# A change to a kernel

A Trainium2 kernel in Tile for eight cores. Each change is traced through the code before it is run; then its result is given, and at the end why.

## The inputs

From the reference program:

~~~python
D_MODEL = 1024
BATCH = 1
SEQ = 1024
DEPTH = 2
CHUNK = 64
N_AB = (DEPTH + 1) // 2
N_C = DEPTH // 2
RMS_EPS = 1e-6
RG_WIDTH = D_MODEL
RG_BLOCKS = 16
RG_BLOCK = RG_WIDTH // RG_BLOCKS
RG_CONV = 4
RG_C = 8.0
HG_HEADS = 8
HG_DK = D_MODEL // HG_HEADS
HG_DV = D_MODEL // HG_HEADS
HG_KW = HG_HEADS * HG_DK
HG_VW = HG_HEADS * HG_DV
AB_SPLITS = (RG_WIDTH, RG_WIDTH, HG_KW, HG_KW, HG_VW, HG_VW)
AB_IN = sum(AB_SPLITS)
AB_OUT = RG_WIDTH + HG_VW
RW_HEAD = 64
RW_HEADS = D_MODEL // RW_HEAD
RW_WIDTH = RW_HEADS * RW_HEAD
RW_DECAY_LORA = 64
RW_AAA_LORA = 64
RW_GN_EPS = 64e-5
kernel_name = "hybrid_rglru_hgrn2_rwkv7_trunk"
_first_inputs = setup_float32
_narrow_inputs = setup_float32
~~~

The reference program's inputs, by name, type and shape, before any split over the cores:

~~~text
x: bfloat16 [1, 1024, 1024]
pre_norm: bfloat16 [2, 1024]
post_norm: bfloat16 [2, 1024]
ab_w_in: bfloat16 [1, 1024, 6144]
ab_w_out: bfloat16 [1, 2048, 1024]
rg_conv_w: bfloat16 [1, 4, 1024]
rg_conv_b: bfloat16 [1, 1024]
rg_w_a: bfloat16 [1, 16, 64, 64]
rg_b_a: bfloat16 [1, 1024]
rg_w_x: bfloat16 [1, 16, 64, 64]
rg_b_x: bfloat16 [1, 1024]
rg_lambda: bfloat16 [1, 1024]
hg_lower_bounds: bfloat16 [3, 1024]
hg_out_norm: bfloat16 [1, 128]
rw_mu: bfloat16 [1, 6, 1024]
rw_w_in: bfloat16 [1, 4, 1024, 1024]
rw_w_out: bfloat16 [1, 1024, 1024]
rw_w0: bfloat16 [1, 1024]
rw_w1: bfloat16 [1, 1024, 64]
rw_w2: bfloat16 [1, 64, 1024]
rw_a0: bfloat16 [1, 1024]
rw_a1: bfloat16 [1, 1024, 64]
rw_a2: bfloat16 [1, 64, 1024]
rw_k_k: bfloat16 [1, 1024]
rw_k_a: bfloat16 [1, 1024]
rw_r_k: bfloat16 [1, 16, 64]
rw_ln_w: bfloat16 [1, 1024]
rw_ln_b: bfloat16 [1, 1024]
~~~

## The kernel

This version passes the check below. Parts that the changes do not touch are left out, as marked.

~~~python
import math
from contextlib import ExitStack
import numpy as np
import concourse.bass as bass
from concourse import mybir
from concourse.libnrt import PhysicalAddress, get_dma_mask_from_physical, logical_to_physical_core_id
CORES = ("core_a", "core_b", "hbm")
BF = mybir.dt.bfloat16
F32 = mybir.dt.float32
AF = mybir.ActivationFunctionType
OP = mybir.AluOpType
AX = mybir.AxisListType
RG = [list(range(8))]
LN_HALF = math.log(0.5)
DECAY = math.exp(-0.5)
def input_shard_spec():
    ch = CORES
    return {
        "x": (None, ch, None),
        "rg_conv_w": (None, None, ch), "rg_conv_b": (None, ch), "rg_b_a": (None, ch),
        "rg_b_x": (None, ch), "rg_lambda": (None, ch), "hg_lower_bounds": (None, ch),
        "rw_w0": (None, ch), "rw_a0": (None, ch), "rw_k_k": (None, ch), "rw_k_a": (None, ch),
        "rw_ln_w": (None, ch), "rw_ln_b": (None, ch), "rg_w_a": (None, ch, None, None),
        "rg_w_x": (None, ch, None, None), "rw_r_k": (None, ch, None),
        "rw_w2": (None, None, ch), "rw_a2": (None, None, ch),
    }
# ... lines 27 to 44 left out
DBG = None
def phys_of(arm, logical):
    return PhysicalAddress.from_phys(logical_to_physical_core_id(logical, arm.node_id_4, trn_type="TRN2"), node_id=arm.node_id_4)
def send_mask(arm, src, dst):
    return get_dma_mask_from_physical(*(logical_to_physical_core_id(c, arm.node_id_4, trn_type="TRN2") for c in (src, dst)))
def kernel(tc, ins, outs):
    import ml_dtypes
    nc = tc.nc
    bf16 = ml_dtypes.bfloat16
    ve, ac, po, pe, sy = nc.vector, nc.scalar, nc.gpsimd, nc.tensor, nc.sync
    cdram = nc.inline_tensor(consts_np().astype(bf16), name="cpack")
    halo_np = np.zeros((8, 8), np.float32)
    for p in range(1, 8):
        halo_np[p - 1, p] = 1.0
    hdram = nc.inline_tensor(halo_np.astype(bf16), name="halo")
    pid = nc.partition_id()
    ndump = [0]
    st, stb, st1, st2, stp = (ExitStack() for _ in range(5))
    with st:
        P = st.enter_context(tc.sbuf_pool(name="persist", bufs=1))
        st.enter_context(stp)
        st.enter_context(stb)
        st.enter_context(st1)
        st.enter_context(st2)
        PS = stp.enter_context(tc.psum_pool(name="ps", bufs=1))
        WB = stb.enter_context(tc.sbuf_pool(name="weights", bufs=1))
        W = st1.enter_context(tc.sbuf_pool(name="work1", bufs=1, side="right"))
        cnt = [0]
        def T(pool, shape, dt, tag, bufs=1):
            cnt[0] += 1
            return pool.tile(shape, dt, name=f"{tag}_{cnt[0]}", tag=tag, bufs=bufs)
        def PJ():
            return T(PS, [128, 2, 512], F32, "pj", 2)
        def MM(dt=F32):
            return T(PS, [128, 512 if dt == F32 else 1024], dt, "mm", 4)
        def FT(n=1024):
            return T(W, [128, n], F32, "F", 5)
        def BT(n=1024):
            return T(W, [128, n], BF, "B", 9)
        def flat(ps):
            return ps[:].rearrange("p h f -> p (h f)")
        def v3(t, j=128):
            return t[:].rearrange("p (c j) -> p c j", j=j)
        def fl(t):
            return t[:].rearrange("p a b -> p (a b)")
        def dump(ap):
            t = T(P, [128, 1024], BF, "dump", 1)
            ve.tensor_copy(out=t[:], in_=ap)
            sy.dma_start(out=outs[0][0, 128 * ndump[0]:128 * ndump[0] + 128, :], in_=t[:])
            ndump[0] += 1
        EX = {n: T(P, [128, 8, 128], BF, "ex_" + n) for n in ("hr", "orr", "hid", "k", "r", "v", "g", "y")}
        EX["halo"] = T(P, [8, 1024], BF, "ex_halo")
        xT = T(WB, [128, 4, 8, 2, 128], BF, "big0")
        stc = ExitStack()
        st.enter_context(stc)
        cc = stc.enter_context(tc.collective(replica_groups=RG, shared_outs=[t[:] for t in EX.values()] + [xT[:]], sems=len(EX) + 4))
        sem_of = dict(zip(EX, cc.sems))
        def exchange(nm, src, **pat):
            dst = EX[nm]
            n = cc.remote_dma_broadcast_einops(dst[:], src, remote_sem=sem_of[nm], **pat)
            cc.wait_inc(sem_of[nm], n, acquire=[dst[:]])
            return dst
        def gather_x(j, src):
            sem = cc.sems[len(EX) + j]
            n = cc.remote_dma_broadcast_einops(xT[:, j], src, remote_sem=sem, repeat="R p k f -> S p R k f")
            cc.wait_inc(sem, n, acquire=[xT[:, j]])
        def a2a(nm, src):
            return exchange(nm, src[:], rearrange="R p S f -> S p R f")
        sync_dep = mybir.DependencyInfo(mybir.DependencyClass.Sync, mybir.DependencyReason.DATA)
        nosync_dep = mybir.DependencyInfo(mybir.DependencyClass.NoSync, mybir.DependencyReason.DATA)
        paced = []
        def paced_load(dst, src, n):
            k = 8 // n
            for q in range(n):
                d = sy.dma_start(out=dst[:, k * q:k * q + k, :], in_=src[:, k * q:k * q + k, :])
                if len(paced) > 1:
                    tc.add_manual_dep(d.ins, paced[-2].ins.name, sync_dep, reason="bounded prefetch")
                paced.append(d)
        x0 = T(P, [128, 1024], BF, "x0")
        sy.dma_start(out=x0[:], in_=ins["x"][0])
        C = T(P, [128, C_END], BF, "C")
        prow = T(W, [8, 128], BF, "prow")
        sy.dma_start(out=C[:, 0:C_NEG], in_=cdram[:, 0:C_NEG])
        sy.dma_start(out=prow[:], in_=ins["pre_norm"][0].rearrange("(k p) -> k p", p=128))
        wi = T(WB, [128, 8, 6, 128], BF, "big1")
        def load_w(s):
            src = ins["ab_w_in"][0][:, bass.ds(pid * 128 + 1024 * s, 128)].rearrange("(k p) n -> p k n", p=128)
            return sy.dma_start(out=wi[:, :, s, :], in_=src)
        load_w(3)
        load_w(2)
# ... lines 135 to 139 left out
        def small(c0, n, src, t=spb):
            sy.dma_start(out=t[:, c0:c0 + n], in_=src)
        small(S_LB, 3, ins["hg_lower_bounds"].rearrange("j p -> p j"))
        small(S_LAM, 1, ins["rg_lambda"][0].unsqueeze(1))
# ... lines 144 to 154 left out
        ve.memset(wbd[:], 0.0)
        for j, nm in enumerate(("rg_w_a", "rg_w_x")):
            for b in range(2):
                sy.dma_start(out=wbd[64 * b:64 * b + 64, j, 64 * b:64 * b + 64], in_=ins[nm][0, b])
        sy.dma_start(out=C[:, C_NEG:C_END], in_=cdram[:, C_NEG:C_END])
        late = load_w(0)
        load_w(4)
        load_w(1)
        load_w(5)
        wo = [T((P, WB)[i], [128, 8, 1024], BF, f"big{2 + i}") for i in range(2)]
        wosrc = ins["ab_w_out"][0].rearrange("(k p) d -> p k d", p=128)
        paced_load(wo[0], wosrc[:, 0:8, :], 4)
        mrow = T(P, [48, 128], BF, "mrow")
        sy.dma_start(out=mrow[:], in_=ins["rw_mu"][0].rearrange("m (k p) -> (m k) p", p=128))
        rows = T(P, [128, 3, 1024], BF, "rows")
        sy.dma_start(out=rows[:, 0, :], in_=ins["post_norm"][0].partition_broadcast(128))
        sy.dma_start(out=rows[:, 1, :], in_=ins["pre_norm"][1].partition_broadcast(128))
        sy.dma_start(out=rows[:, 2, :], in_=ins["post_norm"][1].partition_broadcast(128))
        lnrows = T(P, [128, 2, 128], BF, "lnrows")
        sy.dma_start(out=lnrows[:, 0, :], in_=ins["rw_ln_w"][0].partition_broadcast(128))
        sy.dma_start(out=lnrows[:, 1, :], in_=ins["rw_ln_b"][0].partition_broadcast(128))
        wl = T(P, [128, 8, 128], BF, "wl")
        sy.dma_start(out=wl[:, :, 0:64], in_=ins["rw_w1"][0].rearrange("(k p) j -> p k j", p=128))
        sy.dma_start(out=wl[:, :, 64:128], in_=ins["rw_a1"][0].rearrange("(k p) j -> p k j", p=128))
        w2 = T(P, [128, 128], BF, "w2")
        sy.dma_start(out=w2[0:64, :], in_=ins["rw_w2"][0])
        sy.dma_start(out=w2[64:128, :], in_=ins["rw_a2"][0])
        hal = T(P, [8, 1], BF, "hal")
        sy.dma_start(out=hal[:], in_=hdram[:, bass.ds(pid, 1)])
        paced_load(wo[1], wosrc[:, 8:16, :], 4)
        wr = {}
        def load_wr(m, tag):
            wr[m] = T(WB, [128, 8, 1024], BF, tag)
            paced_load(wr[m], ins["rw_w_in"][0, m].rearrange("(k p) d -> p k d", p=128), 4)
        load_wr(0, "big4")
# ... lines 190 to 192 left out
        def col(c):
            return sp[:, c:c + 1]
        zt = T(W, [128, 512], BF, "zt")
        po.memset(zt[:], 0.0)
        wu = MM()
        for _ in range(4):
            pe.matmul(wu[:], lhsT=zt[:, 0:128], rhs=zt[:], start=True, stop=True)
        sc = T(P, [128, 64], F32, "sc")
        def D1(c):
            return sc[:, c:c + 1]
        ppre = MM(BF)
        pe.transpose(ppre[:, 0:8], prow[:], C[0:8, C_ID:C_ID + 8])
        ve.tensor_copy(out=sp[:, S_PRE:S_PRE + 8], in_=ppre[:, 0:8])
        one_c, eps6, lnh, eps18, lnhk, gneps = 31, 30, 29, 28, 26, 25
        for c_, v_ in ((eps6, 1e-6), (one_c, 1.0), (lnh, LN_HALF), (eps18, 1e-18), (lnhk, 0.5 * math.log(1e9)), (gneps, 64e-5)):
            po.memset(D1(c_), v_)
        ss = T(W, [128, 4], F32, "ss")
        dg = T(W, [128, 128], BF, "dg")
        man = ExitStack()
        st.enter_context(man)
        man.enter_context(tc.manual_schedule(engines={mybir.EngineType.Activation}))
        def lnexp():
            ac.preload_act_table_set("natural_log_exp_and_others")
        def silutanh():
            ac.preload_act_table_set("silu_and_others")
        lnexp()
        jk0 = BT()
        ac.activation(out=jk0[:, 0:512], in_=x0[:, 0:512], func=AF.Square, accum_out=ss[:, 0:1])
        ve.scalar_tensor_tensor(out=jk0[:, 512:1024], in0=x0[:, 512:1024], scalar=1.0, in1=x0[:, 512:1024], op0=OP.mult, op1=OP.mult,
                                accum_out=ss[:, 1:2])
        ve.tensor_tensor(out=ss[:, 2:3], in0=ss[:, 0:1], in1=ss[:, 1:2], op=OP.add)
        ac.activation(out=ss[:, 2:3], in_=ss[:, 2:3], func=AF.Ln, scale=1.0 / 1024, bias=D1(eps6))
        ac.activation(out=ss[:, 2:3], in_=ss[:, 2:3], func=AF.Exp, scale=-0.5)
        ve.tensor_scalar(out=dg[:], in0=ident, scalar1=ss[:, 2:3], scalar2=None, op0=OP.mult)
# ... lines 227 to 235 left out
        tc.add_manual_dep(late.ins, last.ins.name, sync_dep, reason="x first")
        wu = MM()
        for _ in range(8):
            pe.matmul(wu[:], lhsT=dg[:], rhs=uo[:, 2:4].rearrange("p a b c -> p (a b c)"), start=True, stop=True)
        ve.tensor_copy(out=sp[:, S_CW:S_W0], in_=spb[:, S_CW:S_W0])
        ve.tensor_reduce(out=D1(0), in_=sp[:, S_LB:S_LB + 3], axis=AX.X, op=OP.max)
        ve.tensor_scalar(out=sc[:, 1:4], in0=sp[:, S_LB:S_LB + 3], scalar1=D1(0), scalar2=None, op0=OP.subtract)
        ac.activation(out=sc[:, 1:4], in_=sc[:, 1:4], func=AF.Exp)
        ve.scalar_tensor_tensor(out=D1(9), in0=col(S_LAM), scalar=-1.0, in1=col(S_LAM), op0=OP.mult, op1=OP.max)
        ac.activation(out=D1(9), in_=D1(9), func=AF.Exp, scale=-1.0)
        ac.activation(out=D1(9), in_=D1(9), func=AF.Ln, bias=D1(one_c))
        ve.tensor_reduce(out=D1(4), in_=sc[:, 1:4], axis=AX.X, op=OP.add)
        ve.reciprocal(out=D1(4), in_=D1(4))
        ve.tensor_tensor(out=D1(5), in0=D1(2), in1=D1(4), op=OP.mult)
        ve.tensor_scalar(out=D1(6), in0=D1(5), scalar1=-0.5, scalar2=0.5, op0=OP.mult, op1=OP.add)
        ve.tensor_scalar(out=D1(7), in0=D1(5), scalar1=0.5, scalar2=0.5, op0=OP.mult, op1=OP.add)
        ve.tensor_scalar(out=D1(8), in0=D1(6), scalar1=-1.0, scalar2=None, op0=OP.mult)
        ve.tensor_scalar(out=D1(10), in0=col(S_LAM), scalar1=-1.0, scalar2=0.0, op0=OP.mult, op1=OP.max)
        ve.tensor_tensor(out=D1(9), in0=D1(9), in1=D1(10), op=OP.add)
        ve.tensor_scalar(out=D1(10), in0=D1(9), scalar1=2.0, scalar2=None, op0=OP.mult)
        ve.tensor_scalar(out=D1(11), in0=D1(9), scalar1=-4.0, scalar2=None, op0=OP.mult)
        ve.tensor_scalar(out=sc[:, 12:14], in0=sp[:, S_BA:S_BA + 2], scalar1=0.5, scalar2=None, op0=OP.mult)
# ... lines 258 to 266 left out
        def proj_part(ps, sec, ks):
            for k in ks:
                for h in range(2):
                    pe.matmul(ps[:, h, :], lhsT=wi[:, k, sec, :], rhs=xT[:, k // 2, 4 * h:4 * h + 4, k % 2, :], start=(k == 0), stop=(k == 7))
        manpe = ExitStack()
        st.enter_context(manpe)
        manpe.enter_context(tc.manual_schedule(engines={mybir.EngineType.PE}))
# ... lines 274 to 280 left out
        ac.activation(out=thf[:], in_=flat(ps_f), func=AF.Tanh, scale=0.5)
        lnF, G = FT(), FT()
        H = [slice(0, 512), slice(512, 1024)]
# ... lines 284 to 289 left out
        ac.activation(out=qs[:], in_=flat(ps_q), func=AF.Silu)
        lnexp()
        ve.tensor_scalar(out=k1[:], in0=thf[:], scalar1=D1(8), scalar2=D1(6), op0=OP.mult, op1=OP.add)
# ... lines 293 to 301 left out
        def split_exp(Gv, n, j):
            d = FT()
            dv = d[:].rearrange("p (c e j) -> p c e j", e=2, j=j)
            ref = Gv[:, :, 0, j - 1:j].to_broadcast([128, n, j])
            po.tensor_tensor(out=dv[:, :, 0, :], in0=ref, in1=Gv[:, :, 0, :], op=OP.subtract)
            po.tensor_tensor(out=dv[:, :, 1, :], in0=Gv[:, :, 1, :], in1=ref, op=OP.subtract)
            e = BT()
            ac.activation(out=e[:], in_=d[:], func=AF.Exp)
            return e
        def kq(e, j):
            o = BT()
            ov, ev = (t[:].rearrange("p (c e j) -> p c e j", e=2, j=j) for t in (o, e))
            kv, qv = (t[:].rearrange("p (c e j) -> p c e j", e=2, j=j) for t in (k1, qs))
            ve.tensor_tensor(out=ov[:, :, 0, :], in0=ev[:, :, 0, :], in1=kv[:, :, 0, :], op=OP.mult)
            ve.tensor_tensor(out=ov[:, :, 1, :], in0=ev[:, :, 1, :], in1=qv[:, :, 1, :], op=OP.mult)
            return o
        dend = FT()
        ve.tensor_tensor(out=v3(dend), in0=G3[:, :, 127:128].to_broadcast([128, 8, 128]), in1=G3, op=OP.subtract)
        Dd = FT()
        ve.tensor_tensor(out=v3(Dd, 32), in0=G4, in1=G4[:, :, 15:16].to_broadcast([128, 32, 32]), op=OP.subtract)
        ve.tensor_scalar(out=Dd[:], in0=Dd[:], scalar1=40.0, scalar2=-40.0, op0=OP.min, op1=OP.max)
        Eq = BT()
        ac.activation(out=Eq[:], in_=G[:], func=AF.Exp)
        Qc = T(W, [128, 1024], BF, "Qc")
        aend = T(W, [128, 8], F32, "aend")
        ac.activation(out=aend[:], in_=G3[:, :, 127], func=AF.Exp)
        ac.activation(out=xb[:, 3:1027], in_=flat(ps_x), func=AF.Copy)
        Ee = BT()
        ac.activation(out=Ee[:], in_=dend[:], func=AF.Exp)
        Kc = BT()
        ve.tensor_tensor(out=Kc[:], in0=Ee[:], in1=k1[:], op=OP.mult)
# ... lines 333 to 339 left out
        KT = T(W, [128, 8, 128], BF, "KT")
# ... lines 341 to 346 left out
        ac.activation(out=Ei[:], in_=Dd[:], func=AF.Exp, scale=-1.0)
        Kd, Qd = BT(), BT()
        ve.tensor_tensor(out=Kd[:], in0=Ei[:], in1=k1[:], op=OP.mult)
        ac.activation(out=E[:], in_=Dd[:], func=AF.Exp)
        ve.tensor_tensor(out=Qd[:], in0=E[:], in1=qs[:], op=OP.mult)
        KQb = kq(split_exp(Gh, 8, 64), 64)
        ve.tensor_copy(out=fl(KT), in_=pkt[:])
        po.tensor_tensor(out=Qc[:], in0=Eq[:], in1=qs[:], op=OP.mult)
# ... lines 355 to 362 left out
        V = T(W, [128, 8, 128], BF, "V")
# ... lines 364 to 372 left out
        for j, (dst, bia) in enumerate(((thr, 12), (thi, 13))):
# ... lines 374 to 376 left out
        ac.activation(out=tq[:], in_=thr[:], func=AF.Tanh, scale=D1(10), bias=D1(10))
        bx = BT()
        ve.scalar_tensor_tensor(out=bx[:], in0=thi[:], scalar=1.0, in1=xc[:], op0=OP.add, op1=OP.mult)
        gs, hs = BT(), BT()
        ac.activation(out=gs[:], in_=flat(ps_g), func=AF.Silu)
        ac.activation(out=hs[:], in_=flat(ps_hg), func=AF.Silu)
        lnexp()
        a = FT()
        ac.activation(out=a[:], in_=thr[:], func=AF.Exp, scale=D1(11), bias=D1(11))
        ve.scalar_tensor_tensor(out=bx[:], in0=a[:], scalar=1.0, in1=bx[:], op0=OP.add, op1=OP.mult)
        ac.activation(out=tq[:], in_=tq[:], func=AF.Ln, bias=D1(eps18))
        beta = BT()
        ac.activation(out=beta[:], in_=tq[:], func=AF.Exp, scale=0.5, bias=D1(lnh))
        ve.tensor_tensor(out=bx[:], in0=bx[:], in1=beta[:], op=OP.mult)
        U = T(W, [128, 8, 128], BF, "U")
# ... lines 392 to 417 left out
        tc.add_manual_dep(hsc.ins, lastu.ins.name, nosync_dep, reason="state chain first")
        hm = T(W, [128, 8, 128], BF, "hm")
        ve.tensor_tensor(out=fl(hm), in0=hh[:], in1=gs[:], op=OP.mult)
        hr = a2a("hr", hm)
        om = T(W, [128, 8, 128], BF, "om")
        osq, rso = BT(), FT()
        H = [slice(0, 512), slice(512, 1024)]
# ... lines 425 to 440 left out
        for _ in range(6):
            pe.matmul(wu3[:], lhsT=ident, rhs=osq[:, H[1]], start=True, stop=True)
        orr = a2a("orr", om)
# ... lines 444 to 451 left out
        X = st2.enter_context(tc.sbuf_pool(name="work2", bufs=1, reuse_waits="tile", side="right"))
# ... lines 453 to 455 left out
        ve.tensor_copy(out=muc[:].rearrange("p m k -> p (m k)"), in_=pmu[:, 0:48])
# ... lines 457 to 460 left out
        for i_ in range(2):
            po.tensor_tensor(out=wlm[:, :, 64 * i_:64 * i_ + 64], in0=wl[:, :, 64 * i_:64 * i_ + 64],
                             in1=muc[:, 4 + i_, :].unsqueeze(2).to_broadcast([128, 8, 64]), op=OP.mult)
        def F2(n=1024):
            return T(X, [128, n], F32, "F2", 1)
        def B2(n=1024):
            return T(X, [128, n], BF, "B2", 16)
        ve.tensor_copy(out=sp[:, S_W0:S_MU], in_=spc[:, S_W0:S_MU])
        ve.tensor_scalar(out=sc[:, 14:16], in0=sp[:, S_W0:S_W0 + 2], scalar1=0.5, scalar2=None, op0=OP.mult)
        ve.tensor_tensor(out=D1(18), in0=col(S_KK), in1=col(S_KK), op=OP.mult)
        blkk = T(X, [128, 128], BF, "blkk")
        ve.tensor_scalar(out=blkk[:], in0=C[:, C_BLK:C_BLK + 128], scalar1=D1(18), scalar2=None, op0=OP.mult)
        ve.tensor_scalar(out=D1(16), in0=col(S_KA), scalar1=0.5, scalar2=None, op0=OP.mult)
        po.memset(D1(19), 0.5)
        ve.tensor_scalar(out=D1(17), in0=col(S_KA), scalar1=-0.5, scalar2=1.0, op0=OP.mult, op1=OP.add)
# ... lines 476 to 484 left out
        H = [slice(0, 512), slice(512, 1024)]
        def rms2(srcs, c0):
            for h in range(2):
                jk = B2()
                ac.activation(out=jk[:, H[h]], in_=srcs[h], func=AF.Square, accum_out=D1(c0 + h))
            ve.tensor_tensor(out=D1(c0 + 2), in0=D1(c0), in1=D1(c0 + 1), op=OP.add)
            ac.activation(out=D1(c0 + 2), in_=D1(c0 + 2), func=AF.Ln, scale=1.0 / 1024, bias=D1(eps6))
            ac.activation(out=D1(c0 + 2), in_=D1(c0 + 2), func=AF.Exp, scale=-0.5)
            return D1(c0 + 2)
# ... lines 494 to 518 left out
        def mix(m, eng):
            t = B2()
            eng.tensor_tensor(out=t[:], in0=dT[:], in1=mu[:, m].rearrange("p a b -> p (a b)"), op=OP.mult)
            eng.tensor_tensor(out=t[:], in0=t[:], in1=uT[:], op=OP.add)
            c0 = v3(t)[:, :, 0]
            eng.tensor_tensor(out=c0, in0=c0, in1=fix[:, m, :], op=OP.add)
            return t
# ... lines 526 to 545 left out
        def send(nm, src):
            return cc.remote_dma_broadcast_einops(EX[nm][:], src[:], remote_sem=sem_of[nm], rearrange="R p S f -> S p R f")
        def recv(nm, n):
            cc.wait_inc(sem_of[nm], n, acquire=[EX[nm][:]])
            return EX[nm]
        def snd():
            return T(X, [128, 8, 128], BF, "snd", 2)
        def proj_piece(m, pp, s_):
            o = slice(128 * (s_ % 4), 128 * (s_ % 4) + 128)
            for k in range(8):
                pe.matmul(pp[s_ // 4][:, o], lhsT=wr[m][:, k, 128 * s_:128 * s_ + 128], rhs=mixes[m][:, 128 * k:128 * k + 128],
                          start=(k == 0 and s_ % 4 == 0), stop=(k == 7 and s_ % 4 == 3))
        def proj_half(m, pp, h):
            for k in range(8):
                pe.matmul(pp[:], lhsT=mixes[m][:, 128 * k:128 * k + 128], rhs=wr[m][:, k, 512 * h:512 * h + 512], start=(k == 0), stop=(k == 7))
# ... lines 561 to 589 left out
        def dscan(h):
            t4 = slice(4 * h, 4 * h + 4)
            ve.tensor_scalar(out=thz[:, t4, 1:129], in0=thz[:, t4, 1:129], scalar1=1.0, scalar2=None, op0=OP.add)
            ve.tensor_tensor_scan(out=fl(Rc)[:, 516 * h:516 * h + 516], data0=rm129[:, 516 * h:516 * h + 516],
                                  data1=fl(thz)[:, 516 * h:516 * h + 516], initial=0.0, op0=OP.mult, op1=OP.add)
        def dcentre(h):
            t4 = slice(4 * h, 4 * h + 4)
            ve.tensor_copy(out=ac2[:, 0, t4], in_=Rc[:, t4, 64])
            ve.tensor_tensor(out=Rc[:, t4], in0=Rc[:, t4], in1=ac2[:, 0, t4].unsqueeze(2).to_broadcast([128, 4, 129]), op=OP.subtract)
# ... lines 599 to 617 left out
        EA, ER, EI = B2(), B2(), B2()
        def ei(h):
            t4 = slice(4 * h, 4 * h + 4)
            ac.activation(out=v3(EI)[:, t4], in_=Rc[:, t4, 1:129], func=AF.Exp, scale=0.5 * DECAY)
        def ea(h):
            t4 = slice(4 * h, 4 * h + 4)
            ac.activation(out=v3(EA)[:, t4], in_=Rc[:, t4, 0:128], func=AF.Exp, scale=-0.5 * DECAY)
        def rnorm(h):
            ac.activation(out=rn[:, H[h]], in_=rn[:, H[h]], func=AF.Ln, scale=1e9)
            ac.activation(out=rn[:, H[h]], in_=rn[:, H[h]], func=AF.Exp, scale=-0.5, bias=D1(lnhk))
# ... lines 628 to 638 left out
        SC = T(WB, [128, 8, 2, 4, 128], BF, "big0")
        BB = T(WB, [128, 8192], BF, "big1")
        AR = BB[:, 0:2048].rearrange("p (t a j) -> p t a j", t=8, a=2)
# ... lines 642 to 646 left out
        def abside(h):
            t4 = slice(4 * h, 4 * h + 4)
            (ve, po)[h].tensor_tensor(out=hb[:, H[h]], in0=hb[:, H[h]], in1=EI[:, H[h]], op=OP.mult)
            ve.scalar_tensor_tensor(out=kk[:, H[h]], in0=kr[:, H[h]], scalar=col(S_KK), in1=rn[:, H[h]], op0=OP.mult, op1=OP.mult)
            ve.tensor_tensor(out=AR[:, t4, 0, :], in0=v3(kk)[:, t4], in1=v3(EA)[:, t4], op=OP.mult)
            ve.tensor_tensor(out=Bt[:, t4], in0=v3(hb)[:, t4], in1=v3(kk)[:, t4], op=OP.mult)
# ... lines 653 to 659 left out
        PS = st.enter_context(tc.psum_pool(name="ps2", bufs=1, reuse_waits="tile"))
        def M1(dt=F32):
            return T(PS, [128, 512 if dt == F32 else 1024], dt, "m", 5)
        def MW():
            return T(PS, [128, 512], F32, "w", 3)
        def g16(ap):
            return ap.rearrange("p (c j) -> p c j", j=64)
        load = [0.0, 1.0]
        def evac(dst, src, n=512, wide=True):
            cd, ca = 0.06 + (0.00105 if wide else 0.00053) * n, 0.04 + 0.00086 * n
            i = 0 if load[0] + cd <= load[1] + ca else 1
            load[i] += (cd, ca)[i]
            if i == 0:
                ve.tensor_copy(out=dst, in_=src)
            else:
                ac.copy(out=dst, in_=src)
# ... lines 676 to 679 left out
        NN = T(WB, [128, 16, 2, 2, 128], BF, "big3")
        XX = T(X, [128, 4, 8, 128], BF, "mu")
# ... lines 682 to 686 left out
        def rproj(s_):
            if s_ == 0:
                got["pr"] = [MW(), MW()]
            proj_piece(0, got["pr"], s_)
        def rsend():
            sr = snd()
            for h in range(2):
                ac.copy(out=fl(sr)[:, H[h]], in_=got["pr"][h][:])
            got["nr"] = send("r", sr)
            recv("g", ng)
# ... lines 697 to 710 left out
        def rside():
            for h in range(2):
                t4 = slice(4 * h, 4 * h + 4)
                po.tensor_tensor(out=AR[:, t4, 1, :], in0=EX["r"][:, t4], in1=v3(ER)[:, t4], op=OP.mult)
        def vcentre():
            recv("v", got["nv"])
            vr = fl(EX["v"])
            vm = T(X, [128, 16], F32, "vm")
            ve.tensor_reduce(out=vm[:], in_=g16(vr), axis=AX.X, op=OP.add)
            ve.tensor_scalar(out=vm[:], in0=vm[:], scalar1=1.0 / 64, scalar2=None, op0=OP.mult)
            ve.tensor_tensor(out=g16(BB[:, 6144:7168]), in0=g16(vr), in1=vm[:].unsqueeze(2).to_broadcast([128, 16, 64]), op=OP.subtract)
            load[0] += 2.5
        def transposed(src, dst):
            p_ = M1(BF)
            for t in range(8):
                pe.transpose(p_[:, 128 * t:128 * t + 128], src[:, t, :], ident)
            evac(dst, p_[:].rearrange("p (t j) -> p t j", t=8), 1024, wide=False)
        def scores(g, b):
            ps_ = [m_first.pop() if m_first else M1(), M1()]
            for a_ in range(2):
                t = 2 * g + a_
                for lhs, o in ((Bt, 0), (Kt, 128)):
                    for h in range(2):
                        hp = slice(64 * h, 64 * h + 64)
                        pe.matmul(ps_[h][:, 256 * a_ + o:256 * a_ + o + 128], lhsT=lhs[hp, t, :], rhs=AR[hp, t, b, :], start=True, stop=True)
            for h in range(2):
                pv = ps_[h][:].rearrange("p (t a j) -> p t a j", t=2, a=2)
                so = SC[:, 2 * g:2 * g + 2, h].rearrange("p t (a b) j -> p t a b j", b=2)[:, :, :, b, :]
                if b == 0:
                    ve.tensor_tensor(out=so, in0=pv, in1=mA, op=OP.mult)
                    load[0] += 0.6
                else:
                    evac(so, pv)
                    po.tensor_tensor(out=so, in0=so, in1=mR, op=OP.mult)
        def scoresA(g):
            scores(g, 0)
        def scoresR(g):
            scores(g, 1)
        def quad(ap):
            return ap.rearrange("p (q j) -> p q j", j=128)
        def xt(g):
            px = M1(BF)
            for a_ in range(2):
                for h in range(2):
                    o = 256 * a_ + 128 * h
                    pe.transpose(px[:, o:o + 128], SC[:, 2 * g + a_, h, 0, :], ident)
            evac(XX[:, g, 0:4, :], quad(px[:, 0:512]), wide=False)
        FF = []
        WW = []
        def rhs0(g):
            if not WW:
                WW.append(T(WB, [128, 8192], BF, "big5"))
            p_ = M1()
            for a_ in range(2):
                t = 2 * g + a_
                pe.matmul(p_[:, 256 * a_:256 * a_ + 128], lhsT=AR[:, t, 0, :], rhs=AtN, start=True, stop=True)
                for h in range(2):
                    pe.matmul(p_[:, 256 * a_ + 128 + 64 * h:256 * a_ + 192 + 64 * h], lhsT=SC[:, t, h, 2, :], rhs=vt[:, t, 64 * h:64 * h + 64],
                              start=True, stop=True)
            evac(WW[0][:, 512 * g:512 * g + 512], p_[:])
        Nc = {(g, 0): [[SC[:, 2 * g + a_, h, 0, :] for h in range(2)] for a_ in range(2)] for g in range(4)}
        nslot = {}
        def power(g, lev):
            last = lev == 5
            nr = 64 if last else 128
            c0 = 128 - nr
            sl = nslot[g, lev + 1] = nfree.pop(0)
# ... lines 778 to 782 left out
            if lev < 5:
                px = M1()
                xc = 64 if lev == 4 else 128
                for a_ in range(2):
                    for h in range(2):
# ... lines 788 to 793 left out
            Nc[g, lev + 1] = [[nd[:, 2 * a_ + h, :] for h in range(2)] for a_ in range(2)]
        def apply(g, lev):
            last = lev == 6
            W4 = WW[0][:, 512 * g:512 * g + 512].rearrange("p (a b h k) -> p a b h k", a=2, b=2, h=2)
# ... lines 798 to 800 left out
            for a_ in range(2):
                for h in range(2):
                    if last:
                        pe.matmul(pwv[64:128, a_, :, h, :], lhsT=Nc[g, 6][a_][h][0:64, 64:128], rhs=W4[0:64, a_, :, h, :], start=True, stop=True,
                                  tile_position=(0, 64))
                    else:
                        pe.matmul(pwv[:, a_, :, h, :], lhsT=Nc[g, lev][a_][h], rhs=W4[:, a_, :, h, :], start=True, stop=not on_act)
                        if on_act:
                            pe.matmul(pwv[:, a_, :, h, :], lhsT=ident, rhs=W4[:, a_, :, h, :], start=False, stop=True)
            lo = 64 if last else 0
            wv = WW[0][lo:128, 512 * g:512 * g + 512]
            if on_act:
                ac.copy(out=wv, in_=pw[lo:128, :])
                load[1] += 0.48
            else:
                ve.tensor_tensor(out=wv, in0=pw[lo:128, :], in1=wv, op=OP.add)
                load[0] += 0.6
            if lev > 0:
                nfree.append(nslot[g, lev])
        blk = C[:, C_BLK:C_BLK + 128]
        gst = T(X, [128, 16], F32, "gst")
        py = {}
        G = {}
        def setup():
            F4 = T(WB, [128, 4096], F32, "big4")
            G["Wg"], G["Bg"] = F4[:, 1024:2048], F4[:, 2048:3072]
            G["q"] = [F4[:, 3072 + 256 * i:3328 + 256 * i] for i in range(4)] + [F4[:, 256 * i:256 * i + 256] for i in range(4)]
            G["PR"] = WW[0][:, 2048:4096].rearrange("p (t a j) -> p t a j", t=8, a=2)
            G["St"], G["ysn"] = (WW[0][:, 4096 + 1024 * i:5120 + 1024 * i].rearrange("p (t j) -> p t j", t=8) for i in range(2))
            po.memset(G["St"][:, 0, :], 0.0)
        def wpart(t, b, h=None):
            w = WW[0][:, 512 * (t // 2) + 256 * (t % 2) + 128 * b:512 * (t // 2) + 256 * (t % 2) + 128 * b + 128]
            return w if h is None else w[:, 64 * h:64 * h + 64]
        def maps(t):
            p_ = M1()
            if t < 7:
                pe.matmul(p_[:, 0:128], lhsT=wpart(t, 0), rhs=BtT[:, t, :], start=True, stop=False)
                pe.matmul(p_[:, 0:128], lhsT=ident, rhs=ident, start=False, stop=True)
            pe.matmul(p_[:, 128:384], lhsT=ident, rhs=AR[:, t, 1, :].unsqueeze(1).to_broadcast([128, 2, 128]), start=True, stop=False)
            pe.matmul(p_[:, 128:384], lhsT=wpart(t, 0), rhs=SC[:, t, :, 1, :], start=False, stop=True)
            for h in range(2):
                hp = slice(64 * h, 64 * h + 64)
                if t < 7:
                    evac(G["PR"][hp, t], p_[:].rearrange("p (a j) -> p a j", a=4)[hp, 0:2 + h:1 + h, :], 256)
                else:
                    evac(G["PR"][hp, t, 1], p_[hp, 128 + 128 * h:256 + 128 * h], 128)
        def readout_local(t):
            if t % 2 == 0:
                py[t // 2] = MW()
            for h in range(2):
                oh = py[t // 2][:, 128 * (t % 2) + 64 * h:128 * (t % 2) + 64 * h + 64]
                pe.matmul(oh, lhsT=SC[:, t, h, 1, :], rhs=wpart(t, 1, h), start=(t % 2 == 0 and h == 0), stop=False)
                pe.matmul(oh, lhsT=SC[:, t, h, 3, :], rhs=vt[:, t, 64 * h:64 * h + 64], start=False, stop=False)
        def psi(t):
            p2 = got["p2", t] = M1()
            pe.matmul(p2[:, 0:128], lhsT=BtT[:, t, :], rhs=wpart(t, 1), start=True, stop=False)
            pe.matmul(p2[:, 0:128], lhsT=KtT[:, t, :], rhs=vt[:, t, :], start=False, stop=False)
        def chain(t):
            p2 = got["p2", t]
            pe.matmul(p2[:, 0:128], lhsT=G["PR"][:, t, 0], rhs=G["St"][:, t, :], start=False, stop=True)
            ve.scalar_tensor_tensor(out=G["St"][:, t + 1, :], in0=p2[:, 0:128], scalar=alr[:, t:t + 1], in1=blk, op0=OP.mult, op1=OP.mult)
            load[0] += 0.26
        def readout_state(t):
            pe.matmul(py[t // 2][:, 128 * (t % 2):128 * (t % 2) + 128], lhsT=G["PR"][:, t, 1], rhs=G["St"][:, t, :], start=False, stop=(t % 2 == 1))
        def bonus():
            rkr = B2()
            po.tensor_tensor(out=rkr[:], in0=kp[:], in1=fl(EX["r"]), op=OP.mult)
            hsr = T(X, [128, 2], BF, "hsr")
            po.tensor_tensor(out=hsr[:], in0=C[:, C_HS:C_HS + 2], in1=col(S_RK).to_broadcast([128, 2]), op=OP.mult)
            G["rkr"], G["hsr"] = rkr, hsr
        def gate_terms():
            rkr, hsr = G["rkr"], G["hsr"]
            pb = M1()
            for t in range(8):
                pe.matmul(pb[:, 2 * t:2 * t + 2], lhsT=rkr[:, 128 * t:128 * t + 128], rhs=hsr[:], start=True, stop=True)
            bon = T(X, [128, 16], F32, "bon")
            ve.tensor_copy(out=bon[:], in_=pb[:, 0:16])
            Wg, Bg, gr = G["Wg"], G["Bg"], EX["g"]
            po.tensor_tensor(out=quad(Wg), in0=gr[:], in1=lnrows[:, 0, :].unsqueeze(1).to_broadcast([128, 8, 128]), op=OP.mult)
            po.tensor_tensor(out=g16(Bg), in0=g16(fl(EX["v"])), in1=bon[:].unsqueeze(2).to_broadcast([128, 16, 64]), op=OP.mult)
            po.tensor_tensor(out=quad(Bg), in0=quad(Bg), in1=lnrows[:, 1, :].unsqueeze(1).to_broadcast([128, 8, 128]), op=OP.add)
            po.tensor_tensor(out=Bg, in0=Bg, in1=fl(gr), op=OP.mult)
        def norm(g, step):
            s4, cs = slice(4 * g, 4 * g + 4), slice(256 * g, 256 * g + 256)
            ysq, yw = G["q"][g], G["q"][4 + g]
            if step == 0:
                ac.activation(out=ysq, in_=py[g][:, 0:256], func=AF.Square)
                ve.tensor_tensor(out=yw, in0=py[g][:, 0:256], in1=G["Wg"][:, cs], op=OP.mult)
            elif step == 1:
                ve.tensor_reduce(out=gst[:, s4], in_=g16(ysq), axis=AX.X, op=OP.add)
                ac.activation(out=gst[:, s4], in_=gst[:, s4], func=AF.Ln, scale=1.0 / 64, bias=D1(gneps))
                ac.activation(out=gst[:, s4], in_=gst[:, s4], func=AF.Exp, scale=-0.5)
            elif step == 2:
                (po if g < 2 else ve).tensor_tensor(out=g16(yw), in0=g16(yw), in1=gst[:, s4].unsqueeze(2).to_broadcast([128, 4, 64]), op=OP.mult)
            else:
                (po if g < 2 else ve).tensor_tensor(out=yg[:, cs], in0=yw, in1=G["Bg"][:, cs], op=OP.add)
        def send_prep(g):
            pt_ = M1(BF)
            for t_ in range(2):
                pe.transpose(pt_[:, 128 * t_:128 * t_ + 128], yg[:, 256 * g + 128 * t_:256 * g + 128 * t_ + 128], ident)
            (ve.tensor_copy if g < 2 else ac.copy)(out=G["ysn"][:, 2 * g:2 * g + 2, :], in_=pt_[:, 0:256].rearrange("p (t j) -> p t j", t=2))
        def warm(n):
            wu = M1()
            for _ in range(n):
                pe.matmul(wu[:], lhsT=ident, rhs=SC[:, 0, 0].rearrange("p a j -> p (a j)"), start=True, stop=True)
        todo = [(90 + 0.1 * s_, rproj, (s_,)) for s_ in range(8)]
        todo += [(91, rsend, ()), (97.8, scores, (0, 0)), (98.2, scores, (1, 0)), (98.3, abside, (1,)), (98.6, vproj, (0, 0)), (99.4, vproj, (0, 1)),
                 (99.6, xt, (0,)), (100.8, xt, (1,)), (100.9, vproj, (1, 0)), (101.8, vproj, (1, 1)), (102.6, scores, (2, 0)), (103.4, scores, (3, 0)),
                 (104, xt, (2,)), (104.8, xt, (3,)), (104.9, rside, ()), (105.5, vcentre, ()), (107.15, rhs0, (0,)), (107.16, rhs0, (1,)),
                 (108.3, rhs0, (2,)), (108.31, rhs0, (3,)), (110.2, bonus, ()), (110.3, setup, ()), (109.5, scores, (0, 1)), (110.6, scores, (1, 1)),
                 (101.9, transposed, (Bt, BtT)), (102.9, transposed, (Kt, KtT)), (111.7, scores, (2, 1)), (112.8, scores, (3, 1)), (111.6, gate_terms, ())]
        for g in range(4):
            for lev, t_ in enumerate(((101, 102.8, 104.2, 105.8, 107, 108.2), (102, 103.6, 105, 106.4, 107.6, 108.6),
                                      (105.3, 107.2, 108.8, 110, 111.2, 112.4), (106, 107.8, 108.95, 110.15, 111.35, 112.55))[g]):
                todo.append((t_, power, (g, lev)))
            for lev in range(7):
                todo.append((107.5 + 1.15 * lev + 1.5 * (g // 2) + 0.1 * (g % 2), apply, (g, lev)))
        tail = [(maps, 0), (maps, 1), (psi, 0), (chain, 0), (psi, 1), (apply, 2, 6), (apply, 3, 6), (maps, 2), (chain, 1), (readout_local, 0), (readout_local, 1),
                (maps, 3), (psi, 2), (chain, 2), (readout_state, 0), (readout_state, 1), (maps, 4), (readout_local, 2), (readout_local, 3), (psi, 3), (chain, 3),
                (norm, 0, 0), (maps, 5), (psi, 4), (readout_state, 2), (readout_state, 3), (chain, 4), (norm, 0, 1), (maps, 6), (psi, 5), (chain, 5), (norm, 1, 0),
                (norm, 0, 2), (maps, 7), (psi, 6), (readout_local, 4), (readout_local, 5), (readout_state, 4), (readout_state, 5), (chain, 6), (norm, 1, 1),
                (readout_local, 6), (readout_local, 7), (norm, 1, 2), (norm, 0, 3), (norm, 2, 0), (readout_state, 6), (readout_state, 7), (norm, 2, 1), (norm, 1, 3),
                (norm, 3, 0), (norm, 3, 1), (warm, 5), (norm, 2, 2), (norm, 2, 3), (send_prep, 0), (send_prep, 1), (norm, 3, 2), (norm, 3, 3), (send_prep, 2), (send_prep, 3)]
        todo = [e for e in todo if e[1:] not in ((apply, (2, 6)), (apply, (3, 6)))]
        todo += [(130 + 0.01 * i, e[0], e[1:]) for i, e in enumerate(tail)]
        for _, fn, arg in sorted(todo, key=lambda e: e[0]):
            fn(*arg)
        ysn = G["ysn"]
        vr = fl(EX["v"])
        manpe2.close()
        yrc = a2a("y", ysn)
        stc.close()
        wu2 = M1()
        for _ in range(5):
            pe.matmul(wu2[:], lhsT=ident, rhs=ysn[:, 4:8, :], start=True, stop=True)
        pf = [M1() for _ in range(4)]
        Q = [slice(256 * q, 256 * q + 256) for q in range(4)]
        pfw, ob = F2(), T(P, [128, 1024], BF, "ob")
        jkf = B2()
        for q in range(4):
            for k in range(8):
                pe.matmul(pf[q][:, 0:256], lhsT=yrc[:, k, :], rhs=wro[:, k, Q[q]], start=(k == 0), stop=(k == 7))
            if q == 3:
                ac.activation(out=jkf[:, Q[q]], in_=pf[q][:, 0:256], func=AF.Square, accum_out=D1(40 + q))
                ve.tensor_tensor(out=D1(45), in0=D1(40), in1=D1(41), op=OP.add)
                ve.tensor_tensor(out=D1(45), in0=D1(45), in1=D1(42), op=OP.add)
                lastadd = ve.tensor_tensor(out=D1(45), in0=D1(45), in1=D1(43), op=OP.add)
            pw_ = ve.tensor_tensor(out=pfw[:, Q[q]], in0=pf[q][:, 0:256], in1=rows[:, 2, Q[q]], op=OP.mult)
            if q < 3:
                ac.activation(out=jkf[:, Q[q]], in_=pf[q][:, 0:256], func=AF.Square, accum_out=D1(40 + q))
        tc.add_manual_dep(pw_.ins, lastadd.ins.name, nosync_dep, reason="sum of squares first")
        ac.activation(out=D1(45), in_=D1(45), func=AF.Ln, scale=1.0 / 1024, bias=D1(eps6))
        ac.activation(out=D1(45), in_=D1(45), func=AF.Exp, scale=-0.5)
        r3 = D1(45)
        for q in range(4):
            ve.scalar_tensor_tensor(out=ob[:, Q[q]], in0=pfw[:, Q[q]], scalar=r3, in1=x1[:, Q[q]], op0=OP.mult, op1=OP.add)
        if DBG == 2:
            dump(x1[:])
            dump(yg)
            dump(ob[:])
            dump(kr)
            dump(kk[:])
            dump(kp[:])
            return
        allot = T(WB, [128, 4, 8, 256], BF, "big0")
        allo = [allot[:, q] for q in range(4)]
        with tc.collective(replica_groups=RG, shared_outs=[allot[:]], sems=4) as cg:
            for arm in tc.SwitchCoreId([mybir.EngineType.Pool]):
                root = arm.logical - arm.logical % 8
                if arm.logical == root:
                    cg.wait_entry_barrier(synchronizes=[allot[:]])
                    n = sum(send_mask(arm, root + r, root).bit_count() for r in range(1, 8))
                    for q in range(4):
                        cg.wait_inc(cg.sems[q], n, acquire=[allo[q]])
                else:
                    dst = phys_of(arm, root)
                    for q in range(4):
                        cg.remote_dma(allo[q][:, arm.logical % 8, :], ob[:, Q[q]], remote_sem=cg.sems[q], pid=dst.pnc, routing_id=dst.rid,
                                      dma_engine_mask=send_mask(arm, arm.logical, root))
        with tc.If(pid == 0):
            osrc = outs[0][0].rearrange("(r p) d -> p r d", p=128)
            sy.dma_start(out=osrc[:, 0, :], in_=ob[:])
            for q in range(4):
                (ac, sy)[q % 2].dma_start(out=osrc[:, 1:8, Q[q]], in_=allo[q][:, 1:8, :])
~~~

## The check

Each version is built for the chip and then run in the instruction-level simulator with its race detector on. The run must end, and the outputs must be finite and agree with the reference within bounds. A version can fail by a data race, a semaphore race, a deadlock, NaN or inf, wrong values, a read of memory that it has not written, or a refusal by the build. The simulator fills memory that was never written with NaN and refuses most reads of bytes that still belong to an earlier tile. Tile gives a tile its slot at its first write; tiles of one tag take their slots in the order in which the code first writes them, while other ready work may be reordered; a deadlock over slots is found when the kernel is built.

## Change 1, to the kernel above

~~~diff
--- before.py
+++ after.py
@@ -92,10 +92,11 @@
             ve.tensor_copy(out=t[:], in_=ap)
             sy.dma_start(out=outs[0][0, 128 * ndump[0]:128 * ndump[0] + 128, :], in_=t[:])
             ndump[0] += 1
-        EX = {n: T(P, [128, 8, 128], BF, "ex_" + n) for n in ("hr", "orr", "hid", "k", "r", "v", "g", "y")}
+        EX = {n: T(P, [128, 8, 128], BF, "ex_" + n) for n in ("hr", "orr", "hid", "k", "r", "v", "g")}
         EX["halo"] = T(P, [8, 1024], BF, "ex_halo")
         xT = T(WB, [128, 4, 8, 2, 128], BF, "big0")
-        stc = ExitStack()
+        stc, cgst = ExitStack(), ExitStack()
+        st.enter_context(cgst)
         st.enter_context(stc)
         cc = stc.enter_context(tc.collective(replica_groups=RG, shared_outs=[t[:] for t in EX.values()] + [xT[:]], sems=len(EX) + 4))
         sem_of = dict(zip(EX, cc.sems))
@@ -827,7 +828,6 @@
             G["q"] = [F4[:, 3072 + 256 * i:3328 + 256 * i] for i in range(4)] + [F4[:, 256 * i:256 * i + 256] for i in range(4)]
             G["PR"] = WW[0][:, 2048:4096].rearrange("p (t a j) -> p t a j", t=8, a=2)
             G["St"], G["ysn"] = (WW[0][:, 4096 + 1024 * i:5120 + 1024 * i].rearrange("p (t j) -> p t j", t=8) for i in range(2))
-            po.memset(G["St"][:, 0, :], 0.0)
         def wpart(t, b, h=None):
             w = WW[0][:, 512 * (t // 2) + 256 * (t % 2) + 128 * b:512 * (t // 2) + 256 * (t % 2) + 128 * b + 128]
             return w if h is None else w[:, 64 * h:64 * h + 64]
@@ -899,6 +899,12 @@
             for t_ in range(2):
                 pe.transpose(pt_[:, 128 * t_:128 * t_ + 128], yg[:, 256 * g + 128 * t_:256 * g + 128 * t_ + 128], ident)
             (ve.tensor_copy if g < 2 else ac.copy)(out=G["ysn"][:, 2 * g:2 * g + 2, :], in_=pt_[:, 0:256].rearrange("p (t j) -> p t j", t=2))
+        yrc = T(P, [128, 8, 128], BF, "ex_y")
+        CG = {}
+        def open_last():
+            stc.close()
+            allot = CG["allot"] = T(WB, [128, 8192], BF, "big3")
+            CG["cg"] = cgst.enter_context(tc.collective(replica_groups=RG, shared_outs=[allot[:], yrc[:]], sems=7))
         def warm(n):
             wu = M1()
             for _ in range(n):
@@ -915,7 +921,7 @@
                 todo.append((t_, power, (g, lev)))
             for lev in range(7):
                 todo.append((107.5 + 1.15 * lev + 1.5 * (g // 2) + 0.1 * (g % 2), apply, (g, lev)))
-        tail = [(maps, 0), (maps, 1), (psi, 0), (chain, 0), (psi, 1), (apply, 2, 6), (apply, 3, 6), (maps, 2), (chain, 1), (readout_local, 0), (readout_local, 1),
+        tail = [(maps, 0), (maps, 1), (psi, 0), (chain, 0), (psi, 1), (apply, 2, 6), (apply, 3, 6), (open_last,), (maps, 2), (chain, 1), (readout_local, 0), (readout_local, 1),
                 (maps, 3), (psi, 2), (chain, 2), (readout_state, 0), (readout_state, 1), (maps, 4), (readout_local, 2), (readout_local, 3), (psi, 3), (chain, 3),
                 (norm, 0, 0), (maps, 5), (psi, 4), (readout_state, 2), (readout_state, 3), (chain, 4), (norm, 0, 1), (maps, 6), (psi, 5), (chain, 5), (norm, 1, 0),
                 (norm, 0, 2), (maps, 7), (psi, 6), (readout_local, 4), (readout_local, 5), (readout_state, 4), (readout_state, 5), (chain, 6), (norm, 1, 1),
@@ -925,60 +931,60 @@
         todo += [(130 + 0.01 * i, e[0], e[1:]) for i, e in enumerate(tail)]
         for _, fn, arg in sorted(todo, key=lambda e: e[0]):
             fn(*arg)
-        ysn = G["ysn"]
         vr = fl(EX["v"])
         manpe2.close()
-        yrc = a2a("y", ysn)
-        stc.close()
+        cg, allot, ysn = CG["cg"], CG["allot"], G["ysn"]
+        for arm in tc.SwitchCoreId([mybir.EngineType.Pool]):
+            root = arm.logical - arm.logical % 8
+            rank = arm.logical % 8
+            for r in range(8):
+                if r != rank:
+                    phys = phys_of(arm, root + r)
+                    cg.remote_dma(yrc[:, rank, :], ysn[:, r, :], remote_sem=cg.sems[6], pid=phys.pnc, routing_id=phys.rid,
+                                  dma_engine_mask=send_mask(arm, arm.logical, root + r))
+                else:
+                    po.tensor_copy(out=yrc[:, r, :], in_=ysn[:, r, :])
+            cg.wait_inc(cg.sems[6], sum(send_mask(arm, root + r, arm.logical).bit_count() for r in range(8) if r != rank), acquire=[yrc[:]])
         wu2 = M1()
-        for _ in range(5):
+        for _ in range(2):
             pe.matmul(wu2[:], lhsT=ident, rhs=ysn[:, 4:8, :], start=True, stop=True)
+        Q = [slice(256 * q, 256 * q + 256) for q in range(4)]
         pf = [M1() for _ in range(4)]
-        Q = [slice(256 * q, 256 * q + 256) for q in range(4)]
-        pfw, ob = F2(), T(P, [128, 1024], BF, "ob")
-        jkf = B2()
+        pfw, ob, jkf = F2(), T(P, [128, 1024], BF, "ob"), B2()
+        r3 = D1(45)
         for q in range(4):
             for k in range(8):
                 pe.matmul(pf[q][:, 0:256], lhsT=yrc[:, k, :], rhs=wro[:, k, Q[q]], start=(k == 0), stop=(k == 7))
             if q == 3:
                 ac.activation(out=jkf[:, Q[q]], in_=pf[q][:, 0:256], func=AF.Square, accum_out=D1(40 + q))
-                ve.tensor_tensor(out=D1(45), in0=D1(40), in1=D1(41), op=OP.add)
-                ve.tensor_tensor(out=D1(45), in0=D1(45), in1=D1(42), op=OP.add)
-                lastadd = ve.tensor_tensor(out=D1(45), in0=D1(45), in1=D1(43), op=OP.add)
+                for j in range(1, 4):
+                    lastadd = ve.tensor_tensor(out=r3, in0=D1(40) if j == 1 else r3, in1=D1(40 + j), op=OP.add)
             pw_ = ve.tensor_tensor(out=pfw[:, Q[q]], in0=pf[q][:, 0:256], in1=rows[:, 2, Q[q]], op=OP.mult)
             if q < 3:
                 ac.activation(out=jkf[:, Q[q]], in_=pf[q][:, 0:256], func=AF.Square, accum_out=D1(40 + q))
         tc.add_manual_dep(pw_.ins, lastadd.ins.name, nosync_dep, reason="sum of squares first")
-        ac.activation(out=D1(45), in_=D1(45), func=AF.Ln, scale=1.0 / 1024, bias=D1(eps6))
-        ac.activation(out=D1(45), in_=D1(45), func=AF.Exp, scale=-0.5)
-        r3 = D1(45)
+        ac.activation(out=r3, in_=r3, func=AF.Ln, scale=1.0 / 1024, bias=D1(eps6))
+        ac.activation(out=r3, in_=r3, func=AF.Exp, scale=-0.5)
         for q in range(4):
             ve.scalar_tensor_tensor(out=ob[:, Q[q]], in0=pfw[:, Q[q]], scalar=r3, in1=x1[:, Q[q]], op0=OP.mult, op1=OP.add)
-        if DBG == 2:
-            dump(x1[:])
-            dump(yg)
-            dump(ob[:])
-            dump(kr)
-            dump(kk[:])
-            dump(kp[:])
-            return
-        allot = T(WB, [128, 4, 8, 256], BF, "big0")
-        allo = [allot[:, q] for q in range(4)]
-        with tc.collective(replica_groups=RG, shared_outs=[allot[:]], sems=4) as cg:
-            for arm in tc.SwitchCoreId([mybir.EngineType.Pool]):
-                root = arm.logical - arm.logical % 8
-                if arm.logical == root:
-                    cg.wait_entry_barrier(synchronizes=[allot[:]])
-                    n = sum(send_mask(arm, root + r, root).bit_count() for r in range(1, 8))
-                    for q in range(4):
-                        cg.wait_inc(cg.sems[q], n, acquire=[allo[q]])
-                else:
-                    dst = phys_of(arm, root)
-                    for q in range(4):
-                        cg.remote_dma(allo[q][:, arm.logical % 8, :], ob[:, Q[q]], remote_sem=cg.sems[q], pid=dst.pnc, routing_id=dst.rid,
+        pieces = [(cg.sems[q], allot[:, 1536 * q:1536 * q + 1536].rearrange("p (r f) -> p r f", r=3), slice(512 * q, 512 * q + 512), 1) for q in range(2)]
+        pieces += [(cg.sems[2 + q], allot[:, 4096 + 1024 * q:5120 + 1024 * q].rearrange("p (r f) -> p r f", r=4), Q[q], 4) for q in range(4)]
+        for arm in tc.SwitchCoreId([mybir.EngineType.Pool]):
+            root = arm.logical - arm.logical % 8
+            rank = arm.logical % 8
+            if rank == 0:
+                for sem, dst, c, r0 in pieces:
+                    n = sum(send_mask(arm, root + r, root).bit_count() for r in range(r0, r0 + dst.shape[1]))
+                    cg.wait_inc(sem, n, acquire=[dst])
+            else:
+                phys = phys_of(arm, root)
+                for sem, dst, c, r0 in pieces:
+                    if r0 <= rank < r0 + dst.shape[1]:
+                        cg.remote_dma(dst[:, rank - r0, :], ob[:, c], remote_sem=sem, pid=phys.pnc, routing_id=phys.rid,
                                       dma_engine_mask=send_mask(arm, arm.logical, root))
         with tc.If(pid == 0):
             osrc = outs[0][0].rearrange("(r p) d -> p r d", p=128)
             sy.dma_start(out=osrc[:, 0, :], in_=ob[:])
-            for q in range(4):
-                (ac, sy)[q % 2].dma_start(out=osrc[:, 1:8, Q[q]], in_=allo[q][:, 1:8, :])
+            for i, (sem, dst, c, r0) in enumerate(pieces):
+                (ac, sy)[i % 2].dma_start(out=osrc[:, r0:r0 + dst.shape[1], c], in_=dst)
+        cgst.close()
~~~

### Trace

1. The hunks in order.
 - `EX` loses "y", so `len(EX)` goes from 9 (8 names plus halo) to 8. `sems=len(EX) + 4` goes from 13 to 12. A second stack `cgst` is entered under `stc`.
 - `setup` loses `po.memset(G["St"][:, 0, :], 0.0)`.
 - `yrc` becomes a tile of pool P, tag "ex_y". `open_last` closes `stc`, makes `allot` on tag "big3" with 8192 bf16 columns, and opens a collective with 7 semaphores.
 - `tail` gains `(open_last,)` after `(apply, 3, 6)`.
 - The `a2a("y", ysn)` exchange becomes per-core `remote_dma` plus a local Pool copy. The warm loop drops from 5 to 2. The sum of squares becomes a loop, and `D1(45)` is named `r3` earlier.
 - The debug block goes. The final gather uses `pieces`: two of 3 x 512 and four of 4 x 256, with matching output DMAs.

2. Semaphores of the first collective. `sem_of = dict(zip(EX, cc.sems))` takes indices 0 to 7, and `gather_x` uses `cc.sems[len(EX) + j]`, indices 8 to 11 for j = 0..3. That is 12 in all, and 12 are requested. No printed line uses `EX["y"]` or `sem_of["y"]` any longer. This closes.

3. The removed memset. Which bytes did it write, and does anything else write them? `WW[0]` is `T(WB, [128, 8192], BF, "big5")`, made in the first `rhs0`. `G["St"]` is `WW[0][:, 4096:5120]` seen as 8 blocks of 128, so block 0 is columns 4096 to 4223, 256 bytes on each of 128 partitions.

4. Printed writers of `WW[0]`:
 - `rhs0(g)` writes `512 * g` to `512 * g + 512`: g = 0 gives 0 to 511, g = 3 gives 1536 to 2047.
 - `apply` writes the same 512-column windows through `wv`, all below 2048.
 - `maps` writes `G["PR"]`, columns 2048 to 4095.
 - `chain(t)` writes `G["St"][:, t + 1, :]`. For t = 0 that is block 1, columns 4224 to 4351; for t = 3, block 4; for t = 6, block 7, columns 4992 to 5119.
 - `send_prep(g)` writes `G["ysn"]`, columns 5120 to 6143.
 No printed writer reaches 4096 to 4223. Parts of `power` and `apply` are left out, but their printed stores are to the NN slots, XX and `wv`, and the left-out lines carry no change in the diff.

5. Readers of that block. `tail` keeps `(psi, 0), (chain, 0)`. `chain(0)` issues `pe.matmul(p2[:, 0:128], lhsT=G["PR"][:, t, 0], rhs=G["St"][:, t, :], start=False, stop=True)` with t = 0, so its moving operand is block 0. There is no `if t` around it, so the first state step is not skipped. `readout_state(0)` reads the block again as `rhs=G["St"][:, t, :]`.

6. Could the old contents be harmless? The tile on "big5" obtains its slot at its first write, in `rhs0`, and that write covers only columns 0 to 511. Columns 4096 to 4223 are then either never-written NaN or bytes of an earlier tile of that tag. Which one depends on left-out loads, but both are a faulty read. A zero there would have been the initial state of the recurrence; nothing now supplies it. Finding: `chain(0)` reads unwritten memory on every schedule.

7. Does anything earlier in execution break? `open_last` stands after `(apply, 3, 6)` and `(chain, 0)` is at index 3 of `tail`, before it, so the new collective is traced after the faulty matmul. `chain(0)` reads data that no core transfer of the new collective supplies.

8. `allot` on "big3". Does the earlier holder `NN` still have readers? `NN` is [128, 16, 2, 2, 128], 16 x 512 = 8192 bf16 columns, so the slot size is unchanged. `Nc[g, 6]` points into its slots and is last read by `apply(g, 6)`. The two at g = 2, 3 were moved into `tail` and stand just before `(open_last,)`; those at g = 0, 1 have keys 114.4 and 114.5, below 130. All readers precede the new tile in the code, so a slot cycle does not follow from printed lines.

9. The new exchange. For rank 3, destinations are r = 0, 1, 2, 4, 5, 6, 7 at `yrc[:, 3, :]`, and block 3 is filled by `po.tensor_copy(out=yrc[:, r, :], in_=ysn[:, r, :])`, a bf16 SBUF copy that Pool may do. The wait sums `send_mask(arm, root + r, arm.logical).bit_count()` over the same seven senders on `cg.sems[6]`, and acquires the whole of `yrc`. All eight blocks have a writer before `lhsT=yrc[:, k, :]`.

10. Gather ranges. The first two pieces are columns 0 to 1535 and 1536 to 3071, three ranks (1, 2, 3) of 512. The four others start at 4096, 5120, 6144, 7168 and end at 8191, four ranks (4 to 7) of 256. Semaphores are 0, 1 and 2 to 5, with 6 taken by `yrc`: seven in total, matching `sems=7`. Rank 2 sends pieces 0 and 1; rank 7 sends the last four. Output slices `r0:r0 + dst.shape[1]` give 1:4 and 4:8, and row 0 comes from `ob`. Columns 3072 to 4095 are unused and unread.

11. The explicit `wait_entry_barrier` is gone from the root. Does the root still have a reason to be ordered? The collective opens once for both uses, the root itself sends `yrc` blocks in it, and each sender needs all seven `yrc` blocks, the root's included, before its `ob` exists. The root's send comes after its own opening, so an `ob` piece cannot arrive before that.

12. The sum loop: j = 1 adds `D1(40)` and `D1(41)` into `r3`; j = 2 and 3 add columns 42 and 43. `lastadd` is the j = 3 instruction. The values are the old ones.

13. Weighing: the gather, the new exchange and the slot reuse close on printed lines. The missing initialiser of `G["St"][:, 0, :]` is certain on every schedule and is met at `chain(0)`, ahead of all new communication. NaN or wrong values would only be its consequence. The forecast is a read of memory never written in its tile.

Verdict before the run: it reads memory that it has not written, or goes out of bounds (chance of passing: 4 in 100).

### Result

The version read memory that it had not written, or went out of bounds.

~~~text
concourse.bass_interp.WorkerFailure: Worker process crashed during simulation: 1 (exit code 1), 2 (exit code 1), 3 (exit code 1), 4 (exit code 1), 5 (exit code 1), 6 (exit code 1), 7 (exit code 1), 8 (exit code 1)
Worker 1 raised RuntimeError: Attempt to read data for sbuf tensor big5_214_1349 (id: 131) accessed memory that's potentially conflicting with
- big5_27_192 (line 75, id: 32)
(The other workers' errors are in this exception's `raised`, and on stderr.)
~~~

## Trying a fix

Steps 3 to 6 found it: tile `big5_214_1349` is read where it holds bytes of the earlier `big5_27_192`, block 0 of `G["St"]`, which `chain(0)` reads and nothing writes. The removed `po.memset` in `setup` must be restored there, zeroing that state before `chain(0)`.

~~~diff
--- before.py
+++ after.py
@@ -829,4 +829,5 @@
             G["PR"] = WW[0][:, 2048:4096].rearrange("p (t a j) -> p t a j", t=8, a=2)
             G["St"], G["ysn"] = (WW[0][:, 4096 + 1024 * i:5120 + 1024 * i].rearrange("p (t j) -> p t j", t=8) for i in range(2))
+            po.memset(G["St"][:, 0, :], 0.0)
         def wpart(t, b, h=None):
             w = WW[0][:, 512 * (t // 2) + 256 * (t % 2) + 128 * b:512 * (t // 2) + 256 * (t % 2) + 128 * b + 128]
~~~

The memset gives columns 4096 to 4223 of `WW[0]` a writer at key 110.3, before `chain(0)` in the tail, and the other state blocks come from `chain`. It adds no tile or semaphore. The remaining risk lies in the parts the first fault hid: `allot` on "big3", opened while `manpe2` is still active, and the hand-written exchange into `yrc`. Their counts, ranges and semaphore total of seven close, so a pass is likely. Chance of passing: 85 in 100.

The patched version passed the check.

The run confirms that restoring the zeroing of block 0 is enough in the simulator, and the patch cures the fault; the patched version was not run on a chip. It gives up only the change's removal of that `po.memset`. The message names the two tiles but not block 0 or `chain(0)`; that link comes from the code. The run tested the exchange and the gather together, so neither is proven alone. No other printed place needs the same mending.

## Why change 1 failed

The rule that decides the case is the check's: the simulator refuses most reads of bytes that still belong to an earlier tile, and this one was refused. Before the change, the memset in `setup` wrote block 0 under the new tile ahead of both of its readers. The message gives no instruction; `chain(0)` stands before `readout_state(0)` in `tail`, so its matmul is the likely reader.

A chip would be harmed (not run): by the code, the recurrence would start from whatever the slot held, and the matmul would feed it into `G["St"][:, 1, :]` and the later states.

The trace in hindsight. The forecast was right, and steps 3 to 6 decided it. Step 6 left open whether the bytes were never written or an earlier tile's; the message settles the second. Step 4 relied in part on left-out lines of `power` and `apply`, and both results agree with it. It errs where it calls the stores of those two functions to the NN slots and XX printed: of their stores only the one to `wv`, in `apply`, is printed.

Step 11 is sound: its seven `yrc` blocks are the ones that arrive remotely, the root's among them, and the eighth is the local `po.tensor_copy`. `cg.wait_inc` holds no engine, but `yrc[:]` is in its `acquire`, so the matmuls that read `yrc` wait for the count, and no `ob` exists before the root's block has come.

The doubts over `open_last` and the gather are settled for the simulator by the patched version, which keeps both.

To carry over. When a memset of one block of a tile is removed, list every writer of exactly those columns under that tile and look at the first loop trip, where a recurrence reads block t and writes block t + 1.
